# A change to a kernel

A Trainium2 kernel in raw Bass for eight cores. Each change is traced through the code before it is run; then its result is given, and at the end why.

## The inputs

From the reference program:

~~~python
D_MODEL = 1024
BATCH = 1
SEQ = 1024
DEPTH = 2
CHUNK = 64
N_EVEN = (DEPTH + 1) // 2
N_ODD = DEPTH // 2
D_FF = 4 * D_MODEL
RMS_EPS = 1e-6
RET_WIDTH = D_MODEL // 2
RET_HEADS = 4
RET_HEAD_DIM = RET_WIDTH // RET_HEADS
RET_ROPE_BASE = 10000.0
GN_EPS = 1e-5
POOL_WIDTH = D_MODEL - RET_WIDTH
POOL_WINDOWS = (2, 4, 8, 16)
POOL_GROUPS = len(POOL_WINDOWS)
POOL_GROUP_DIM = POOL_WIDTH // POOL_GROUPS
AB_IN_WIDTH = 4 * RET_WIDTH + POOL_WIDTH
AB_OUT_WIDTH = RET_WIDTH + POOL_WIDTH
ATT_HEADS = 16
ATT_HEAD_DIM = D_MODEL // ATT_HEADS
LEFT_CHUNKS = 8
BAND = (LEFT_CHUNKS + 1) * CHUNK
REL_CLIP = 128
N_REL = 2 * REL_CLIP + 1
NEG_INF = -1e30
kernel_name = "hybrid_retention_pool_chunkattn_trunk"
_drawn_inputs = setup_inputs
def setup_inputs(seed: int = 0) -> dict:
    key = jax.random.key(seed)
    ks = jax.random.split(key, 16)
    f32 = jnp.float32
    def nrm(k, shape, scale):
        return jax.random.normal(k, shape, f32) * scale
    return {
        "x": nrm(ks[0], (BATCH, SEQ, D_MODEL), 1.0),
        "mix_norm": 1.0 + nrm(ks[1], (DEPTH, D_MODEL), 0.05),
        "ffn_norm": 1.0 + nrm(ks[2], (DEPTH, D_MODEL), 0.05),
        "w_ffn_in": nrm(ks[3], (DEPTH, D_MODEL, D_FF), D_MODEL ** -0.5),
        "w_ffn_out": nrm(ks[4], (DEPTH, D_FF, D_MODEL), D_FF ** -0.5),
        "ab_w_in": nrm(ks[5], (N_EVEN, D_MODEL, AB_IN_WIDTH), D_MODEL ** -0.5),
        "ab_gn_gain": 1.0 + nrm(ks[6], (N_EVEN, RET_WIDTH), 0.05),
        "ab_w_pool": nrm(ks[7], (N_EVEN, POOL_GROUPS, POOL_GROUP_DIM, POOL_GROUP_DIM), POOL_GROUP_DIM ** -0.5),
        "ab_pool_scale": 1.0 + nrm(ks[8], (N_EVEN, POOL_WIDTH), 0.1),
        "ab_w_out": nrm(ks[9], (N_EVEN, AB_OUT_WIDTH, D_MODEL), AB_OUT_WIDTH ** -0.5),
        "c_w_qkv": nrm(ks[10], (N_ODD, D_MODEL, 3 * D_MODEL), D_MODEL ** -0.5),
        "c_rel_bias": nrm(ks[11], (N_ODD, ATT_HEADS, N_REL), 0.5),
        "c_w_out": nrm(ks[12], (N_ODD, D_MODEL, D_MODEL), D_MODEL ** -0.5),
        "final_norm": 1.0 + nrm(ks[13], (D_MODEL,), 0.05),
    }
def setup_inputs(seed=0):
    import zlib
    import numpy as np
    out = dict(_drawn_inputs(seed))
    spreads = {}
    factors = {'ab_gn_gain': 2.897, 'c_rel_bias': 2.669}
    for name, (base, spread) in spreads.items():
        noise = np.random.default_rng([zlib.crc32(name.encode()), seed]).standard_normal(out[name].shape)
        drawn = base * np.exp(spread * noise) if base else spread * noise
        out[name] = __import__('jax').numpy.asarray(drawn.astype(out[name].dtype))
    for name, factor in factors.items():
        out[name] = (out[name] * factor).astype(out[name].dtype)
    return out
~~~

## The kernel

This version passes the check below. Parts that the changes do not touch are left out, as marked.

~~~python
from contextlib import ExitStack
import concourse.bass as bass
from concourse import mybir
CORES = 8
P = 128
D = 1024
S = 1024
KT = D // P
OWN = S // CORES
CHUNK = 64
BACK = 8 * CHUNK
WIN = BACK + OWN
PRE = S - WIN
WB, PB = WIN // P, PRE // P
HW = WIN // 2
BANK = 512
# ... lines 17 to 19 left out
HALO = max(POOL_WINDOWS)
EDGE = max(POOL_WINDOWS)
FB = 4
PAIRS = 8
DH = 64
# ... lines 25 to 33 left out
KB = PB + WB - 1
# ... lines 35 to 38 left out
U_MLP0 = U_OUT0 + KT
# ... lines 40 to 44 left out
U_BACK1 = U_IN1 + KT * FB
N_UNITS = U_BACK1 + KT * FB
# ... lines 47 to 50 left out
PARTS = ((0, BANK), (BANK, BANK // 2), (BANK + BANK // 2, BANK // 2))
# ... lines 52 to 54 left out
IN1 = [(j, p) for js in ((0, 1), *((j,) for j in range(2, 2 * FB))) for ps in ((0, 1), (2, 3)) for j in js for p in ps]
IN1_END = [max(n for n, (i, _) in enumerate(IN1) if i == j) for j in range(2 * FB)]
HIDDEN_TURN, HIDDEN_HI = 4, 5
C_K0 = 0
# ... lines 59 to 75 stand in the diff
T_GN = T_ID + P
T_PS = T_GN + RET_HEADS
T_CNT = T_PS + GROUPS
T_KD = T_CNT + GROUPS * WB * EDGE
# ... lines 80 to 85 left out
class Chain:
    def __init__(self, eng, sem):
        self.eng, self.sem, self.k = eng, sem, 0
    def link(self, ins):
        ins.then_inc(self.sem, 1)
        self.k += 1
        self.eng.wait_ge(self.sem, self.k)
# ... lines 93 to 96 left out
def places(first, more, skip_up=False):
# ... lines 98 to 110 left out
        place, before, times = free.pop(0)
# ... lines 112 to 120 left out
def halves(x):
    return x.rearrange("p (c n) -> p c n", c=2)
def trunk(nc, weights, x_in, gains_in, small, rot, decay, w_pool, bias_in, gain_in, out):
    with ExitStack() as ctx:
        def sb(name, shape, dt=F32):
            return ctx.enter_context(nc.sbuf_tensor(name, shape, dt))
        def sem(name):
            return ctx.enter_context(nc.semaphore(name))
# ... lines 129 to 133 left out
        X = sb("X", [P, KT, WIN])
        g_at = place()
        G_hi = sb("G_hi", [P, KT, HALO + WIN], F32R)
        G_lo = sb("G_lo", [P, KT, HALO + WIN], F32R)
        a_at = place()
        A_hi = sb("A_hi", [P, KT, WIN], F32R)
        A_lo = sb("A_lo", [P, KT, WIN], F32R)
        raw = sb("raw", [P, RAW, D])
        W_hi = sb("W_hi", [P, SLOTS, D], F32R)
        W_lo = sb("W_lo", [P, SLOTS, D], F32R)
        R = sb("R", [P, S])
        T = sb("T", [P, T_ALL])
        gains = sb("gains", [P, 4 * KT])
        warm = sb("warm", [P, P])
        eps = sb("eps", [P, 2])
        WP = sb("WP", [P, GROUPS * P])
        R_tok = sb("R_tok", [P, PB + WB])
        ss_tok = sb("ss_tok", [P, PB + WB])
        sd_tok = sb("sd_tok", [P, PB + WB])
        KD = sb("KD", [P, RET_HEADS * KB])
        v_sum = sb("v_sum", [P, (PB + WB) * RET_HEADS])
        row = sb("row", [P, 4 * 2 * PAIRS])
        stat = sb("stat", [P, 8])
        gn_stat = sb("gn_stat", [P, 3 * WB + 1])
# ... lines 158 to 164 stand in the diff
            return M[:, at:at + n]
        ident = T[:, T_ID:T_ID + P]
        Gp_hi = alias("Gp_hi", [P, KT, PRE], F32R, a_at)
        Gp_lo = alias("Gp_lo", [P, KT, PRE], F32R, a_at + 4 * KT * PRE)
        Xf = X[:, :, :].rearrange("p k n -> p (k n)")
# ... lines 170 to 173 left out
        kp = alias("kp", [P, PRE], F32, a_at + 4 * (WIN * (KT + 3) + KB * P))[:, :]
        state = [a_lo(f"state{h}", k, WB * P) for h, k in enumerate((5, 2, 6, 7))]
        cos, sin = m(0, S), m(1024, S)
        kT = [m(2048 + WIN * h, WIN) for h in range(RET_HEADS)]
        TR = m(4608, S)
        qT, q_dec, gate, sg, O, sq, probs = (m(5632 + WIN * i, WIN) for i in range(7))
        XP = m(5632, KT * PRE).rearrange("p (k n) -> p k n", k=KT)
        dec = m(10112, RET_HEADS * 2 * P)
        HWIN = HALO + WIN
        tok, summed = m(11136, HWIN), [m(11792, HWIN), TR[:, 0:HWIN]]
        pooled_y = m(12448, WIN)
        SQ = [TR, m(11136, S)]
        T_hi = alias("T_hi", [P, 3, PAIRS_FB, HW], F32R, m_at)
        T_lo = alias("T_lo", [P, 3, PAIRS_FB, HW], F32R, m_at + 4 * 3 * PAIRS_FB * HW)
# ... lines 188 to 194 stand in the diff
        ks_at = a_at + 4 * WB * D
        K_s = [[alias(f"K_s{i}{a}", [P, WIN], F32R, ks_at + 4 * WIN * (2 * i + a)) for a in (0, 1)] for i in (0, 1)]
        K_lo = [alias(f"K_lo{i}", [P, WIN], F32R, ks_at + 4 * WIN * (4 + i)) for i in (0, 1)]
        XT = m(0, D)
# ... lines 199 to 233 left out
        def product_w(x, lo):
            at = BANK * (HALF_SPLIT[x][0] % 2)
            return (W_hi, W_lo)[lo][:, HALF_SPLIT[x][0] // 2, at:at + BANK]
        def blocks4(x):
            return x.rearrange("p (m c) -> p m c", c=P)
        def product_raw(fb, j, name):
            u1, u2 = up_units(fb, j)
            if name == "M5":
                return blocks4(sum5[:, :])
            return raw_quarter(u2 if name in ("M7", "M4") else u1, name in ("M2", "M3", "M4"))
        def up_units(fb, j):
            u = U_MLP0 + 2 * KT * fb + 2 * j
            return u, u + 1
        def up_bank(j, of):
            return ((4, 5, 6), (7, 2, 3))[j % 2][of]
        def up_ps(j, of):
            return PS[:, up_bank(j, of), 0:HW]
        def w_part(u, lo):
            n = SPLIT[u][0]
            if n < SLOTS:
                return (W_hi, W_lo)[lo][:, n, :]
            n -= SLOTS
            if n < IN_G_SLOTS:
                return (in_g_hi, in_g_lo)[lo][:, n, :]
            return more[n - IN_G_SLOTS][lo][:, :]
        raw_landed = [sem(f"raw_landed{i}") for i in range(RAW + IN_X + IN_G + ONCE)]
# ... lines 260 to 266 stand in the diff
        dec_landed, wp_landed = sem("dec_landed"), sem("wp_landed")
        g_hi, g_ready, sq_ready, ss_added = sem("g_hi"), sem("g_ready"), sem("sq_ready"), sem("ss_added")
        stat_done, ss_ready, sd_ready, inv_ready = sem("stat_done"), sem("ss_ready"), sem("sd_ready"), sem("inv_ready")
        spread_done, r_ready = sem("spread_done"), sem("r_ready")
# ... lines 271 to 279 left out
        a_hi, a_ready = sem("a_hi"), sem("a_ready")
# ... lines 281 to 284 left out
        bias_landed = [sem(f"bias_landed{i}") for i in range(NBIAS)]
        s_done, negm_ready, exp_done, share_ready = sem("s_done"), sem("negm_ready"), sem("exp_done"), sem("share_ready")
        pt_done, pt_ready, o_done, o_ready = sem("pt_done"), sem("pt_ready"), sem("o_done"), sem("o_ready")
        ot_done, at_hi, at_ready = sem("ot_done"), sem("at_hi"), sem("at_ready")
# ... lines 289 to 296 stand in the diff
            sem("t_made"), sem("t_hi"), sem("t2_ready"), sem("t3_ready"), sem("t4_ready"))
        n_turned, n_hi, n_ready = sem("n_turned"), sem("n_hi"), sem("n_ready")
        h_relued, h_squared, h_turned = sem("h_relued"), sem("h_squared"), sem("h_turned")
        h_hi, h_ready = sem("h_hi"), sem("h_ready")
# ... lines 301 to 306 left out
        def window_of(c):
            return PS[:, pair_of(c):pair_of(c) + 2, 0:HW]
# ... lines 309 to 311 left out
        def o_ps(n):
            return PS[:, 5, HW:HW + DH] if n % 2 == 0 else PS[:, 7, P:P + DH] if n < 2 * PAIRS - 3 else PS[:, 3, 0:DH]
# ... lines 314 to 320 left out
        def _(sp):
            def unit(u):
                place, before = LAND[u]
                if before is not None and is_up(before):
                    fb, n = divmod(before - U_MLP0, 2 * KT)
                    sp.wait_ge(up_ready, PRODUCTS * fb + AT[n // 2, ("M3", "M4")[n % 2]] + 1)
# ... lines 327 to 333 left out
            for k in range(KT):
                if k == 0:
                    sp.dma_start(raw[:, 0, 0:BANK], weights[0, :, 0:BANK]).then_inc(first_landed, 16)
                sp.dma_start(XP[:, k, :], x_in[k, :, 0:PRE]).then_inc(xp_landed[k], 16)
                sp.dma_start(X[:, k, :], x_in[k, :, PRE:S]).then_inc(x_landed[k], 16)
# ... lines 339 to 344 left out
            for half, cols in enumerate((slice(0, Y_CUT), slice(Y_CUT, D))):
                sp.wait_ge(y_ready[half], 1)
                sp.dma_start(out[:, cols], Y[:, cols]).then_inc(out_landed, 16)
            sp.wait_ge(out_landed, 32)
        @block.gpsimd
        def _(pool):
            pool.wait_ge(x_landed[KT - 1], 16)
            pool.dma_start(T[:, :], small).then_inc(const_landed, 16)
            pool.dma_start(M[:, 0:2 * S], rot).then_inc(rot_landed, 16)
            pool.dma_start(WP[:, :], w_pool).then_inc(wp_landed, 16)
# ... lines 355 to 361 stand in the diff
                    pool.wait_ge(negm_ready, n - NBIAS + 1)
                elif n == NBIAS - 1:
                    pool.wait_ge(xt_copied, 2)
# ... lines 365 to 368 left out
        def _(pe):
            def passes(u, hi, lo):
                return (w_part(u, 0), hi), (w_part(u, 0), lo), (w_part(u, 1), hi)
            def col_unit(u, c, hi, lo, first=HALO, width=HW, order=range(KT), ready=None, before={}, prior=False):
                pe.wait_ge(w_lo, whole(u + 1))
                if c < 2:
                    pe.wait_ge(v_read, 5 + c)
                else:
                    pe.wait_ge(unit_read, c - 1)
                for n, k in enumerate(order):
                    if n in before:
                        before[n]()
                    if ready is not None:
                        pe.wait_ge(*ready(k))
                    for i, (w, x) in enumerate(passes(u, hi, lo)):
                        for half in (0, 1):
                            last = pe.matmul(PS[:, pair_of(c) + half, 0:width], w[:, P * k:P * (k + 1)],
                                             x[:, k, first + width * half:first + width * (half + 1)],
                                             start=(n == 0 and i == 0), stop=(n == KT - 1 and i == 2))
                        if prior:
                            x = Gp_hi if x is hi else Gp_lo
                            last = pe.matmul(PS[:, 4 + c % 2, 0:PRE], w[:, P * k:P * (k + 1)], x[:, k, :],
                                             start=(n == 0 and i == 0), stop=(n == KT - 1 and i == 2))
                last.then_inc(unit_done, 1)
            def row_tile(to, u, kk, hi, lo, start, stop):
                cols = slice(BANK * kk, BANK * (kk + 1))
# ... lines 395 to 401 left out
            def norm_sums(v, blocks, bank=6):
                pe.wait_ge(ss_added, KT * (v + 1))
# ... lines 404 to 407 left out
            def norm_spread(v, blocks, bank=6):
                pe.wait_ge(inv_ready, v + 1)
                spread(bank * BANK, R_tok[:, 0:blocks]).then_inc(spread_done, 1)
# ... lines 411 to 415 left out
            def turn_keys(h):
# ... lines 417 to 419 left out
                for b in range(KB):
                    of = kp[:, P * b:P * (b + 1)] if b < PB else kT[h][:, P * (b - PB):P * (b - PB + 1)]
# ... lines 422 to 464 left out
            for j in range(KT // 2):
# ... lines 466 to 469 left out
                for b, kk in [(b, kk) for b in range(PB + WB) for kk in (0, 1)] if end else [
# ... lines 471 to 475 left out
                    if b < PB:
                        hi, lo = (x[:, k, P * b:P * (b + 1)] for x in (Gp_hi, Gp_lo))
                    else:
                        at = HALO + P * (b - PB)
                        hi, lo = (x[:, k, at:at + P] for x in (G_hi, G_lo))
# ... lines 481 to 485 left out
            for h in range(RET_HEADS):
# ... lines 487 to 496 left out
                col_unit(U_K0 + h, C_K0 + h, G_hi, G_lo, before=before, prior=True)
            for h in range(RET_HEADS):
# ... lines 499 to 502 left out
                col_unit(u, c, G_hi, G_lo, before=before_q)
                col_unit(u + 1, c + 1, G_hi, G_lo, before=before_g)
                retention(h)
                col_unit(u + 2, c + 2, G_hi, G_lo, first=0, width=HWIN // 2,
                         before={RET_TURN: lambda h=h: turn_retention(h)})
            def mixed(k):
                return (head_ready, k + 1) if k < RET_HEADS else (pool_ready, k - RET_HEADS + 1)
            for n in range(KT):
# ... lines 511 to 562 stand in the diff
            def turn_queries(half):
                pe.wait_ge(q1_read, half + 1)
                for g in range(PAIRS // 2):
                    at = BANK * half + P * g
                    last = pe.transpose(PS[:, 6 + half, P * g:P * (g + 1)], Q_tok[:, at:at + P], ident)
                last.then_inc(q1_turned, 1)
            def turn_own(half):
                pe.wait_ge(qs_ready, half + 1)
                for g in range(KT // 2):
                    k = KT // 2 * half + g
                    last = pe.transpose(PS[:, 6 + half, P * g:P * (g + 1)], X[:, k, BACK:WIN], ident)
                last.then_inc(x_turned, 1)
            for u, half, j in V1_UNITS:
                pe.wait_ge(w_lo, whole(u + 1))
                for b in range(WB):
                    if j == 0 and half == 0 and b == 1:
                        norm_spread(2, WB)
                    if j == 0 and half == 0 and b == 3:
                        pe.wait_ge(unit_read, C_K1 + 1)
# ... lines 582 to 603 left out
            def key_tiles(g, ks):
                u = U_K1B + g - 1
                for k in ks:
                    if k == 0:
# ... lines 608 to 610 left out
                        else:
                            pe.wait_ge(unit_read, C_K1 + g)
# ... lines 613 to 619 left out
            def out_tile(j, half, kk):
                u, k = U_OUT1 + OUT1.index((j, half)), 2 * j + kk
                pe.wait_ge(w_lo, whole(u + 1))
                pe.wait_ge(at_ready, [i for i, (_, pairs) in enumerate(TURNED) if k in pairs][0] + 1)
                if k == 0:
                    pe.wait_ge(unit_read, C_K1 + PAIRS)
# ... lines 626 to 672 left out
            def attend(g, a):
# ... lines 674 to 677 left out
                cols = slice(DH * n, DH * (n + 1))
# ... lines 679 to 760 left out
        def _(act):
            link = Chain(act, act_step).link
            def slot_free(before):
                if isinstance(before, tuple):
                    act.wait_ge(up_done, before[1] + 1)
                else:
                    act.wait_ge(unit_done, whole(before + 1))
            def split_product(x):
                j, name = ORDER[x % PRODUCTS]
                fb = x // PRODUCTS
                (u1, u2), pair = up_units(fb, j), PAIRS_FB * fb + j
                slot_free(HALF_SPLIT[x][1])
                if name == "M1":
                    act.wait_ge(raw_landed[LAND[u1][0]], 16 * landing(u1))
                elif name == "M4":
# ... lines 776 to 782 stand in the diff
                act.wait_ge(raw_landed[LAND[u][0]], 16 * landing(u))
                before = SPLIT[u][1]
                if before is not None:
                    slot_free(before)
# ... lines 787 to 792 left out
                act.copy(w_part(u, 0), landed_at(u)).then_inc(w_hi, 1)
            def square(v, k):
                if k >= 2:
                    act.wait_ge(ss_added, KT * v + k - 1)
                act.activation(SQ1[k % 2], X[:, k, :], ACT.Square).then_inc(sq_ready, 1)
            def norm_root(v, blocks):
                act.wait_ge(ss_ready, v + 1)
                act.activation(sd_tok[:, 0:blocks], ss_tok[:, 0:blocks], ACT.Sqrt, bias=eps[:, 0:1],
                               scale=1.0 / D).then_inc(sd_ready, 1)
            def norm_factor(v, width, bank=6, func=ACT.Copy):
                act.wait_ge(spread_done, v + 1)
                act.activation(R[:, 0:width], PSf[:, bank * BANK:bank * BANK + width], func).then_inc(r_ready, 1)
# ... lines 805 to 810 left out
            for k in range(KT):
                act.wait_ge(xp_landed[k], 16)
                act.activation(Gp_hi[:, k, :], XP[:, k, :], ACT.Copy, scale=gained(0, k)).then_inc(gp_hi, 1)
                act.activation(G_hi[:, k, 0:HALO], XP[:, k, PRE - HALO:PRE], ACT.Copy, scale=gained(0, k))
                act.wait_ge(x_landed[k], 16)
                act.activation(G_hi[:, k, HALO:HWIN], X[:, k, :], ACT.Copy, scale=gained(0, k)).then_inc(g_hi, 1)
# ... lines 817 to 819 left out
            for k in range(KT):
                if k >= 2:
                    act.wait_ge(ss_added, k - 1)
                act.activation(SQ[k % 2][:, 0:PRE], XP[:, k, :], ACT.Square)
                act.activation(SQ[k % 2][:, PRE:S], X[:, k, :], ACT.Square).then_inc(sq_ready, 1)
            def decay_keys(h):
# ... lines 826 to 830 left out
                for b in range(KB):
                    at = 6 * BANK + P * b
                    last = act.activation(k_tok[:, P * b:P * (b + 1)], PSf[:, at:at + P], ACT.Copy,
                                          scale=KD[:, KB * h + b:KB * h + b + 1])
# ... lines 835 to 845 left out
            def pool_split(i):
                act.wait_ge(mix_done, i + 1)
                act.activation(A_hi[:, RET_HEADS + i, :], PSf[:, 6 * BANK:6 * BANK + WIN], ACT.Copy,
                               scale=T[:, T_PS + i:T_PS + i + 1]).then_inc(pool_hi, 1)
            for h in range(RET_HEADS):
# ... lines 851 to 857 left out
                act.wait_ge(unit_read, c + 2)
# ... lines 859 to 870 left out
                act.activation(gn_stat[:, WB:2 * WB], gn_stat[:, 0:WB], ACT.Sqrt, bias=eps[:, 1:2],
                               scale=1.0 / P).then_inc(gn_sd, 1)
                act.wait_ge(gn_done, h + 1)
                act.copy(A_hi[:, h, :], O).then_inc(head_hi, 1)
# ... lines 875 to 881 left out
            for k in range(KT):
# ... lines 883 to 886 left out
                act.wait_ge(unit_read, C_OUT0 + k + 1)
                if k % 2 == 0:
                    act.activation(G_hi[:, k, HALO:HALO + HW], X[:, k, 0:HW], ACT.Copy, scale=g).then_inc(first_hi, 1)
                    act.wait_ge(diff_made, m + 1)
                    act.activation(G_hi[:, k, HALO + HW:HWIN], diff, ACT.Copy, scale=g).then_inc(first_hi, 1)
                    if m:
                        act.wait_ge(t_made, 3 * m)
                    act.activation(diff_g, diff, ACT.Copy, scale=g).then_inc(diff_scaled, 1)
                else:
                    act.activation(b22_g, X[:, k, HW:WIN], ACT.Copy, scale=g).then_inc(b22_scaled, 1)
                    for i in range(3):
                        act.wait_ge(t_made, 3 * m + i + 1)
                        act.copy(T_hi[:, i, m, :], t_sum[i]).then_inc(t_hi, 1)
                        if i == 0:
# ... lines 901 to 910 stand in the diff
                for i, (j, name) in enumerate(ORDER):
                    pair = PAIRS_FB * fb + j
                    if i and i + EARLY < PRODUCTS:
# ... lines 914 to 937 stand in the diff
                tile_hi(fb, KT - 2)
                tile_hi(fb, KT - 1)
                u = U_MLP0 + 2 * KT * fb + KT
                for k in range(KT):
                    ahead(u, k)
                    if fb == FB - 1:
                        act.wait_ge(x_made, k + 1)
                        act.activation(G_hi[:, k, HALO:HWIN], X[:, k, :], ACT.Copy, scale=gained(2, k)).then_inc(g_hi, 1)
# ... lines 946 to 949 left out
            def copy_queries(half):
                act.wait_ge(q1_turned, half + 1)
                for a in (0, 1):
                    own = slice(DH * a, DH * (a + 1))
# ... lines 954 to 956 left out
            def copy_own(half):
                act.wait_ge(x_turned, half + 1)
                act.copy(XT[:, BANK * half:BANK * (half + 1)], PS[:, 6 + half, :]).then_inc(xt_copied, 1)
            def keys_hi(g):
                act.wait_ge(unit_read, C_K1 + g + 1)
# ... lines 962 to 968 left out
            for u, half, j in V1_UNITS:
# ... lines 970 to 972 left out
                if j == KT // 2 - 1:
                    for b in range(WB):
# ... lines 975 to 978 left out
                        act.activation(V1[:, b, BANK * half:BANK * (half + 1)], PS[:, value_bank(half, b), :], ACT.Copy,
                                       scale=R_tok[:, b:b + 1]).then_inc(v1_read, 1)
# ... lines 981 to 989 left out
            def copy_probs(n):
                act.wait_ge(pt_done, n + 1)
                act.copy(PT[n % 2], PT_PS).then_inc(pt_ready, 1)
            def outputs_hi(i):
                of, k = ot_ps(i)
                act.wait_ge(ot_done, i + 1)
                act.copy(AT_hi[:, k, :].rearrange("p g n -> p (g n)"), of).then_inc(at_hi, 1)
# ... lines 997 to 1032 left out
            def last_square(i):
                first, n = PARTS[i]
# ... lines 1035 to 1081 left out
        def _(dve):
            link = Chain(dve, dve_step).link
# ... lines 1084 to 1093 left out
            def add_squares(v, k, width):
                of, total = (SQ1 if v else SQ)[k % 2][:, 0:width], (SS2 if v == 2 else R)[:, 0:width]
# ... lines 1096 to 1113 left out
            def split_first(half, landed, ready):
                cols = slice(BANK * half, BANK * (half + 1))
# ... lines 1116 to 1193 left out
            def rotate_query(h):
# ... lines 1195 to 1206 left out
                dve.tensor_tensor(qT, qT, TR[:, win], ALU.add).then_inc(q_rot, 1)
# ... lines 1208 to 1210 left out
                dve.tensor_tensor(blocks(q_dec), blocks(qT), from_start.to_broadcast([P, WB, P]),
                                  ALU.mult).then_inc(q_decayed, 1)
            def pool_low(i):
                dve.wait_ge(pool_hi, i + 1)
                low(A_lo[:, RET_HEADS + i, :], PSf[:, 6 * BANK:6 * BANK + WIN], T[:, T_PS + i:T_PS + i + 1],
                    A_hi[:, RET_HEADS + i, :]).then_inc(pool_ready, 1)
            def pool_window(i):
# ... lines 1218 to 1223 left out
                while lag < w:
                    nxt, at = summed[step % 2], 2 * lag - 1
                    ins = dve.tensor_tensor(nxt[:, at:HWIN], cur[:, at:HWIN], cur[:, at - lag:HWIN - lag], ALU.add)
                    if step == 0:
                        ins.then_inc(unit_read, 1)
                        dve.wait_ge(unit_read, c + 1)
# ... lines 1230 to 1241 left out
                dve.tensor_tensor(edges(pooled_y), edges(pooled_y), edges(tok[:, HALO:HWIN]),
                                  ALU.subtract).then_inc(pooled, 1)
            for h in range(RET_HEADS):
# ... lines 1245 to 1257 left out
                dve.tensor_tensor(halves(gate), window_of(c + 1), halves(R[:, win]), ALU.mult).then_inc(unit_read, 1)
                dve.wait_ge(score_done, h + 1)
                for b in range(WB):
                    cols = slice(P * b, P * (b + 1))
                    dve.scalar_tensor_tensor(out=probs[:, cols], in0=PSf[:, 4 * BANK + P * b:4 * BANK + P * (b + 1)],
                                             scalar=R_tok[:, PB + b:PB + b + 1], in1=dec[:, 2 * P * h:P * (2 * h + 1)],
                                             op0=ALU.mult, op1=ALU.mult).then_inc(p_ready, 1)
# ... lines 1265 to 1273 left out
                dve.tensor_tensor(blocks(O), blocks(PSf[:, 6 * BANK:6 * BANK + WIN]), inverse.to_broadcast([P, WB, P]),
                                  ALU.mult).then_inc(o_scaled, 1)
                dve.wait_ge(ret_turned, h + 1)
                dve.scalar_tensor_tensor(out=O, in0=PSf[:, 4 * BANK:4 * BANK + WIN], scalar=T[:, T_GN + h:T_GN + h + 1],
                                         in1=gate, op0=ALU.mult, op1=ALU.mult).then_inc(gn_done, 1)
                dve.wait_ge(head_hi, h + 1)
                dve.tensor_tensor(A_lo[:, h, :], O, A_hi[:, h, :].bitcast(F32), ALU.subtract).then_inc(head_ready, 1)
                pool_window(h)
            def split_product(x):
                j, name = ORDER[x % PRODUCTS]
                fb = x // PRODUCTS
                pair = PAIRS_FB * fb + j
                def of(name):
                    return product_raw(fb, j, name)
                def put_sum(to, a, b):
                    dve.tensor_tensor(of(to), a, b, ALU.add).then_inc(up_sum, 1)
                if name == "M1":
                    for u in up_units(fb, j):
# ... lines 1292 to 1299 stand in the diff
                    put_sum("M6", of("M5"), of("M1"))
                elif name == "M2":
                    dve.wait_ge(up_sum, len(SUMS) * pair + 3)
                    put_sum("M3", of("M6"), of("M2"))
            def ahead(u, n):
                if n >= KT - 2 and u + KT < U_K1:
                    fb = (u + KT - U_MLP0) // (2 * KT)
                    for x in range(2 * (n - KT + 2), 2 * (n - KT + 3)):
                        split_product(PRODUCTS * fb + x)
                else:
                    split(u + n + 2)
            def sum_inputs(k):
                m, g = k // 2, gained(1, k)
                left, right = X[:, k, 0:HW], X[:, k, HW:WIN]
                dve.wait_ge(unit_read, C_OUT0 + k + 1)
                if k % 2 == 0:
                    dve.tensor_tensor(diff, left, right, ALU.subtract).then_inc(diff_made, 1)
# ... lines 1317 to 1320 left out
                    low(G_lo[:, k, HALO + HW:HWIN], diff, g, G_hi[:, k, HALO + HW:HWIN]).then_inc(first_ready, 1)
                    return
                dve.wait_ge(diff_scaled, m + 1)
                dve.scalar_tensor_tensor(out=t_sum[0], in0=right, scalar=g, in1=diff_g, op0=ALU.mult,
                                         op1=ALU.add).then_inc(t_made, 1)
                dve.wait_ge(b22_scaled, m + 1)
                dve.scalar_tensor_tensor(out=t_sum[1], in0=X[:, k - 1, HW:WIN], scalar=gained(1, k - 1), in1=b22_g,
                                         op0=ALU.mult, op1=ALU.subtract).then_inc(t_made, 1)
                dve.wait_ge(t_made, 3 * m + 1)
                dve.scalar_tensor_tensor(out=t_sum[2], in0=left, scalar=g, in1=t_sum[0], op0=ALU.mult,
                                         op1=ALU.subtract).then_inc(t_made, 1)
                for i, ready in enumerate((t2_ready, t3_ready, t4_ready)):
                    if i == 1:
                        dve.wait_ge(b2_hi, m + 1)
                        low(G_lo[:, k, HALO:HWIN], X[:, k, :], g, G_hi[:, k, HALO:HWIN]).then_inc(b2_ready, 1)
                    dve.wait_ge(t_made, 3 * m + i + 1)
                    dve.wait_ge(t_hi, 3 * m + i + 1)
                    dve.tensor_tensor(T_lo[:, i, m, :], t_sum[i], T_hi[:, i, m, :].bitcast(F32),
                                      ALU.subtract).then_inc(ready, 1)
            for k in range(KT):
# ... lines 1341 to 1347 stand in the diff
                sum_inputs(k)
                if k == KT - 1:
                    split_product(EARLY - 1)
                    split_product(EARLY)
                add_squares(1, k, WIN)
            def tile_lo(fb, n):
                dve.wait_ge(a_hi, KT * fb + n + 1)
                dve.tensor_tensor(A_lo[:, n, :], (c1, c2)[n % 2][n // 2 % 2], A_hi[:, n, :].bitcast(F32),
                                  ALU.subtract).then_inc(a_ready, 1)
            for fb in range(FB):
# ... lines 1358 to 1397 stand in the diff
                        dve.wait_ge(r_ready, 2)
                    dve.wait_ge(unit_done, whole(u + k + 1))
                    dve.tensor_tensor(halves(scaled[k % 2]), window_of(c + k), halves(R[:, 0:WIN]),
                                      ALU.mult).then_inc(unit_read, 1)
                    dve.wait_ge(unit_read, c + k + 1)
                    last = dve.tensor_tensor(X[:, k, :], X[:, k, :], scaled[k % 2], ALU.add)
                    if fb == FB - 1:
                        last.then_inc(x_made, 1)
                        dve.wait_ge(x_made, k + 1)
                        dve.wait_ge(g_hi, KT + k + 1)
                        low(G_lo[:, k, HALO:HWIN], X[:, k, :], gained(2, k), G_hi[:, k, HALO:HWIN]).then_inc(g_ready, 1)
                        add_squares(2, k, WIN)
            def keys_in(g):
# ... lines 1411 to 1413 left out
                dve.tensor_tensor(halves(K_in), PS[:, 0:2, 0:HW], halves(R[:, 0:WIN]), ALU.mult).then_inc(unit_read, 1)
            def keys_split(g):
                dve.wait_ge(k1_hi, g + 1)
                dve.wait_ge(unit_read, C_K1 + g + 1)
# ... lines 1418 to 1436 left out
            for u, half, j in V1_UNITS:
# ... lines 1438 to 1443 left out
                if j == KT // 2 - 1:
                    dve.wait_ge(unit_done, whole(u + 2))
                    dve.tensor_scalar(Q_tok[:, BANK * half:BANK * (half + 1)], PS[:, 6 + half, :], R_tok[:, WB - 1:WB],
                                      DH ** -0.5, ALU.mult, ALU.mult).then_inc(q1_read, 1)
            def biased(n):
# ... lines 1449 to 1451 left out
                dve.tensor_tensor_reduce(halves(prob[n % 4]), PS[:, 2 + 2 * a:4 + 2 * a, 0:HW], halves(bias[n % NBIAS]), -1.0,
                                         3.0e38, ALU.add, ALU.min, row[:, n:n + 1]).then_inc(negm_ready, 1)
            def output(n):
                dve.wait_ge(o_done, n + 1)
                dve.wait_ge(share_ready, n // 2 + 1)
                dve.tensor_scalar(O_tok[:, DH * n:DH * (n + 1)], o_ps(n), row[:, 32 + n:33 + n], None,
                                  ALU.mult).then_inc(o_ready, 1)
# ... lines 1459 to 1461 left out
            def outputs_lo(i):
                of, k = ot_ps(i)
                dve.wait_ge(at_hi, i + 1)
                dve.tensor_tensor(AT_lo[:, k, :].rearrange("p g n -> p (g n)"), of,
                                  AT_hi[:, k, :].rearrange("p g n -> p (g n)").bitcast(F32),
                                  ALU.subtract).then_inc(at_ready, 1)
# ... lines 1468 to 1501 left out
            def residual(half):
                cols = slice(BANK * half, BANK * (half + 1))
                dve.wait_ge(unit_done, whole(U_OUT1 + OUT1.index((KT // 2 - 1, half)) + 1))
                dve.tensor_tensor(XT[:, cols], XT[:, cols], PS[:, half, :], ALU.add).then_inc(xt_added, 1)
            def residual_last(half):
                dve.wait_ge(unit_done, whole(U_BACK1 + KT * FB // 2 * (half + 1)))
                for i in LAST_PARTS[half]:
                    first, n = PARTS[i]
# ... lines 1510 to 1513 left out
                for i in LAST_PARTS[half]:
                    first, n = PARTS[i]
# ... lines 1516 to 1584 left out
def kernel(x, mix_norm, ffn_norm, w_ffn_in, w_ffn_out, ab_w_in, ab_gn_gain, ab_w_pool, ab_pool_scale, ab_w_out,
# ... lines 1586 to 1606 left out
    for fb in range(FB):
        cols = slice(fb * D, (fb + 1) * D)
# ... lines 1609 to 1659 left out
~~~

## The check

Each version is built for the chip and then run in the instruction-level simulator with its race detector on. The run must end, and the outputs must be finite and agree with the reference within bounds. A version can fail by a data race, a semaphore race, a deadlock, NaN or inf, wrong values, a read of memory that it has not written, or a refusal by the build. The simulator fills memory that was never written with NaN and refuses most reads of bytes that still belong to an earlier tile.

## Change 1, to the kernel above

~~~diff
--- before.py
+++ after.py
@@ -59,17 +59,19 @@
 C_HEAD = C_K0 + RET_HEADS
 C_OUT0 = C_HEAD + 3 * RET_HEADS
 C_MLP0 = C_OUT0 + KT
-C_K1 = C_MLP0 + 2 * KT * FB
+C_K1 = C_MLP0 + KT * FB
 PAIRS_FB = KT // 2
 PRODUCTS = 7 * PAIRS_FB
 SUMS = ("M5", "M7", "M6", "M3")
+MINUS = ("M6", "M7", "M4")
 HALF_SLOTS = 2 * SLOTS
 EARLY = HALF_SLOTS - 1
 def product_order():
     order = []
-    for j in range(PAIRS_FB):
-        order += [(j, "M1"), (j, "M5"), (j, "M6")] + [(j - 1, "M4")] * (j > 0) + [(j, "M2"), (j, "M7"), (j, "M3")]
-    return order + [(PAIRS_FB - 1, "M4")]
+    for j in range(PAIRS_FB - 1):
+        order += [(j, "M1"), (j, "M5"), (j, "M2")] + [(j - 1, "M4")] * (j > 0) + [(j, "M6"), (j, "M3"), (j, "M7")]
+    j = PAIRS_FB - 1
+    return order + [(j, "M1"), (j, "M5"), (j - 1, "M4"), (j, "M6"), (j, "M2"), (j, "M7"), (j, "M3"), (j, "M4")]
 ORDER = product_order()
 AT = {jm: x for x, jm in enumerate(ORDER)}
 T_ID = 0
@@ -158,7 +160,7 @@
         fin = sb("fin", [P, 8])
         sum5 = sb("sum5", [P, BANK])
         m_at = place()
-        M = sb("M", [P, 13184])
+        M = sb("M", [P, 13440])
         PS = ctx.enter_context(nc.psum_tensor("PS", [P, 8, BANK], F32))
         PSf = PS[:, :, :].rearrange("p b n -> p (b n)")
         def m(at, n):
@@ -188,7 +190,7 @@
         c_at = 6 * PAIRS_FB * HW
         c1 = [m(c_at + WIN * i, WIN) for i in (0, 1)]
         c2 = [m(c_at + WIN * (2 + i), WIN) for i in (0, 1)]
-        SQ1, SS2 = c1, m(0, WIN)
+        SQ1, SS2 = [m(12160 + WIN * i, WIN) for i in (0, 1)], m(0, WIN)
         scaled = [m(c_at + WIN * (4 + i), WIN) for i in (0, 1)]
         diff, diff_g, b22_g, *t_sum = (m(c_at + WIN * 4 + HW * i, HW) for i in range(6))
         V1 = alias("V1", [P, WB, D], F32, a_at)
@@ -260,7 +262,7 @@
         w_hi, w_lo, unit_done, unit_read = sem("w_hi"), sem("w_lo"), sem("unit_done"), sem("unit_read")
         x_landed = [sem(f"x_landed{i}") for i in range(KT)]
         xp_landed = [sem(f"xp_landed{i}") for i in range(KT)]
-        x_again = [sem(f"x_again{i}") for i in range(KT)]
+        x_again = [sem(f"x_again{i}") for i in (0, 1)]
         const_landed, const_set, rot_landed = sem("const_landed"), sem("const_set"), sem("rot_landed")
         gains_landed, first_landed, first_lo = sem("gains_landed"), sem("first_landed"), sem("first_lo")
         gp_hi, gp_ready = sem("gp_hi"), sem("gp_ready")
@@ -289,8 +291,8 @@
         xt_added, xt_sq, xt_sd, xt_inv, xg_ready = (
             sem("xt_added"), sem("xt_sq"), sem("xt_sd"), sem("xt_inv"), sem("xg_ready"))
         up_hi, up_ready, up_done, up_sum = sem("up_hi"), sem("up_ready"), sem("up_done"), sem("up_sum")
-        q_kept, c11_read, u_made, v_made = sem("q_kept"), sem("c11_read"), sem("u_made"), sem("v_made")
-        c22_made, x_made = sem("c22_made"), sem("x_made")
+        q_kept, r_kept, u_kept, q_read = sem("q_kept"), sem("r_kept"), sem("u_kept"), sem("q_read")
+        c12_made, c22_made, c21_made, x_made = sem("c12_made"), sem("c22_made"), sem("c21_made"), sem("x_made")
         diff_made, first_hi, first_ready = sem("diff_made"), sem("first_hi"), sem("first_ready")
         diff_scaled, b22_scaled, b2_hi, b2_ready = sem("diff_scaled"), sem("b22_scaled"), sem("b2_hi"), sem("b2_ready")
         t_made, t_hi, t2_ready, t3_ready, t4_ready = (
@@ -355,7 +357,7 @@
             pool.dma_start(dec, decay).then_inc(dec_landed, 16)
             pool.wait_ge(pv_done, WB * RET_HEADS)
             for k in range(KT):
-                pool.dma_start(X[:, k, :], x_in[k, :, PRE:S]).then_inc(x_again[k], 16)
+                pool.dma_start(X[:, k, :], x_in[k, :, PRE:S]).then_inc(x_again[k // 4], 16)
             pool.wait_ge(r_ready, 3)
             for n in range(2 * PAIRS):
                 if n >= NBIAS:
@@ -511,52 +513,66 @@
                 col_unit(U_OUT0 + n, C_OUT0 + n, A_hi, A_lo, first=0, order=(0, 1, 2, 4, 5, 6, 3, 7),
                          ready=mixed if n == 0 else None, before={4: lambda: pool_product(GROUPS - 1)} if n == 0 else {})
             t1, t2 = slice(HALO, HALO + HW), slice(HALO + HW, HWIN)
-            def product(fb, j, name, bank, start, hi, lo, ready=None):
+            def product(fb, j, name, bank, start, of, ready=None):
                 x = PRODUCTS * fb + AT[j, name]
                 pe.wait_ge(up_ready, x + 1)
                 for m in range(PAIRS_FB):
                     if ready is not None and fb == 0 and j == 0:
                         pe.wait_ge(ready, m + 1)
-                    for i, (w, b) in enumerate(((0, hi(m)), (0, lo(m)), (1, hi(m)))):
+                    hi, lo = of(m)
+                    for i, (w, b) in enumerate(((0, hi), (0, lo), (1, hi))):
                         last = pe.matmul(up_ps(j, bank), product_w(x, w)[:, P * m:P * (m + 1)], b,
                                          start=start and m == 0 and i == 0, stop=(m == PAIRS_FB - 1 and i == 2),
                                          skip_group_check=True)
                 last.then_inc(up_done, 1)
-            def up_m4(fb, j):
-                pe.wait_ge(c22_made, PAIRS_FB * fb + j + 1)
-                product(fb, j, "M4", 2, False, lambda m: T_hi[:, 2, m, :], lambda m: T_lo[:, 2, m, :], t4_ready)
+            def left(k):
+                return G_hi[:, k, t1], G_lo[:, k, t1]
+            def right(k):
+                return G_hi[:, k, t2], G_lo[:, k, t2]
+            def summed(i, m):
+                return T_hi[:, i, m, :], T_lo[:, i, m, :]
             for fb in range(FB):
-                for j in range(PAIRS_FB):
+                for j, name in ORDER:
                     pair = PAIRS_FB * fb + j
-                    c = C_MLP0 + 2 * KT * fb + 2 * j
-                    if j >= 2:
-                        pe.wait_ge(c11_read, pair - 1)
-                    product(fb, j, "M1", 0, True, lambda m: G_hi[:, 2 * m, t1], lambda m: G_lo[:, 2 * m, t1], first_ready)
-                    if j:
-                        pe.wait_ge(unit_read, c - 2 if j == 1 else c - 3)
-                    product(fb, j, "M5", 1, True, lambda m: G_hi[:, 2 * m, t2], lambda m: G_lo[:, 2 * m, t2], first_ready)
-                    if j >= 2:
-                        pe.wait_ge(unit_read, c - 2)
-                    product(fb, j, "M6", 2, True, lambda m: T_hi[:, 0, m, :], lambda m: T_lo[:, 0, m, :], t2_ready)
-                    if j:
-                        up_m4(fb, j - 1)
-                    pe.wait_ge(q_kept, pair + 1)
-                    product(fb, j, "M2", 0, False, lambda m: G_hi[:, 2 * m + 1, t1], lambda m: G_lo[:, 2 * m + 1, t1],
-                            b2_ready)
-                    pe.wait_ge(u_made, pair + 1)
-                    product(fb, j, "M7", 2, False, lambda m: T_hi[:, 1, m, :], lambda m: T_lo[:, 1, m, :], t3_ready)
-                    pe.wait_ge(v_made, pair + 1)
-                    product(fb, j, "M3", 1, False, lambda m: G_hi[:, 2 * m + 1, t2], lambda m: G_lo[:, 2 * m + 1, t2])
-                    if fb == 0 and j == 0:
+                    c = C_MLP0 + KT * fb
+                    if name == "M1":
+                        if j >= 2:
+                            pe.wait_ge(c21_made, pair - 1)
+                        product(fb, j, name, 0, True, lambda m: left(2 * m), first_ready)
+                    if name == "M5":
+                        if j == 1:
+                            pe.wait_ge(unit_read, c)
+                        if j >= 2:
+                            pe.wait_ge(c12_made, pair - 1)
+                        product(fb, j, name, 2, True, lambda m: right(2 * m), first_ready)
+                    if name == "M2":
+                        if j >= 2:
+                            pe.wait_ge(q_read, pair - 1)
+                        product(fb, j, name, 1, True, lambda m: left(2 * m + 1), b2_ready)
+                    if name == "M6":
+                        pe.wait_ge(q_kept, pair + 1)
+                        product(fb, j, name, 0, False, lambda m: summed(0, m), t2_ready)
+                    if name == "M3":
+                        pe.wait_ge(r_kept, pair + 1)
+                        product(fb, j, name, 2, False, lambda m: right(2 * m + 1))
+                    if name == "M7":
+                        pe.wait_ge(u_kept, pair + 1)
+                        product(fb, j, name, 0, False, lambda m: summed(1, m), t3_ready)
+                    if name == "M4":
+                        pe.wait_ge(c22_made, pair + 1)
+                        product(fb, j, name, 0, False, lambda m: summed(2, m), t4_ready)
+                    if fb == 0 and (j, name) == (0, "M7"):
                         norm_sums(1, WB, bank=0)
-                    if fb == 0 and j == 1:
+                    if fb == 0 and (j, name) == (1, "M7"):
                         norm_spread(1, WB, bank=0)
-                up_m4(fb, PAIRS_FB - 1)
                 if fb == 0:
                     pe.wait_ge(r_ready, 2)
+                pe.wait_ge(c12_made, PAIRS_FB * (fb + 1))
+                pe.wait_ge(q_read, PAIRS_FB * (fb + 1))
+                pe.wait_ge(c21_made, PAIRS_FB * (fb + 1))
                 for n in range(KT):
                     i = 2 * KT * fb + KT + n
-                    col_unit(U_MLP0 + i, C_MLP0 + i, A_hi, A_lo, first=0,
+                    col_unit(U_MLP0 + i, C_MLP0 + KT * fb + n, A_hi, A_lo, first=0,
                              ready=(lambda k, fb=fb: (a_ready, KT * fb + k + 1)) if n == 0 else None)
             col_unit(U_K1, C_K1, G_hi, G_lo, ready=lambda k: (g_ready, KT + k + 1))
             norm_sums(2, WB)
@@ -776,7 +792,8 @@
                     act.wait_ge(raw_landed[LAND[u2][0]], 16 * landing(u2))
                 elif name in SUMS:
                     act.wait_ge(up_sum, len(SUMS) * pair + SUMS.index(name) + 1)
-                act.copy(blocks4(product_w(x, 0)), product_raw(fb, j, name)).then_inc(up_hi, 1)
+                act.activation(blocks4(product_w(x, 0)), product_raw(fb, j, name), ACT.Copy,
+                               scale=-1.0 if name in MINUS else 1.0).then_inc(up_hi, 1)
             def split(u):
                 if u >= N_UNITS:
                     return
@@ -901,10 +918,15 @@
                             act.activation(G_hi[:, k, HALO:HWIN], X[:, k, :], ACT.Copy, scale=g).then_inc(b2_hi, 1)
                 square(1, k)
             def tile_hi(fb, n):
-                c_tile = (c1, c2)[n % 2][n // 2 % 2]
-                act.wait_ge(unit_read, C_MLP0 + 2 * KT * fb + n + 1)
-                cols = slice(0, WIN) if n % 2 else slice(HW, WIN)
-                link(act.activation(c_tile[:, cols], c_tile[:, cols], ACT.Relu))
+                pair, c_tile = PAIRS_FB * fb + n // 2, (c1, c2)[n % 2][n // 2 % 2]
+                if n % 2 == 0:
+                    act.wait_ge(q_read, pair + 1)
+                    act.wait_ge(c12_made, pair + 1)
+                    link(act.activation(c_tile, c_tile, ACT.Relu))
+                else:
+                    act.wait_ge(c22_made, pair + 1)
+                    act.wait_ge(c21_made, pair + 1)
+                    link(act.activation(c_tile[:, HW:WIN], c_tile[:, HW:WIN], ACT.Relu, scale=-1.0))
                 link(act.activation(c_tile, c_tile, ACT.Square))
                 act.copy(A_hi[:, n, :], c_tile).then_inc(a_hi, 1)
             for fb in range(FB):
@@ -914,24 +936,28 @@
                         split_product(PRODUCTS * fb + i + EARLY)
                     elif i in (PRODUCTS - 4, PRODUCTS - 2):
                         split(U_MLP0 + 2 * KT * fb + KT + (i == PRODUCTS - 2))
+                    if name not in ("M2", "M3", "M7"):
+                        act.wait_ge(up_done, PRODUCTS * fb + i + 1)
                     if name == "M1":
                         if j >= 2:
-                            act.wait_ge(a_ready, KT * fb + 2 * j - 2)
-                        act.wait_ge(up_done, PRODUCTS * fb + i + 1)
-                        act.copy(c2[j % 2][:, 0:HW], up_ps(j, 0)).then_inc(q_kept, 1)
+                            act.wait_ge(a_ready, KT * fb + 2 * j - 3)
+                        act.copy(c1[j % 2][:, 0:HW], up_ps(j, 0)).then_inc(q_kept, 1)
                         if i == 0:
                             split_product(PRODUCTS * fb + EARLY - 1)
                             split_product(PRODUCTS * fb + EARLY)
                         if j:
                             tile_hi(fb, 2 * j - 2)
-                    if name == "M2":
-                        if fb == 0 and j == 0:
-                            act.wait_ge(ss_added, 2 * KT)
-                        act.wait_ge(up_done, PRODUCTS * fb + i + 1)
-                        act.activation(c1[j % 2][:, 0:HW], up_ps(j, 0), ACT.Relu).then_inc(c11_read, 1)
-                        if j:
-                            tile_hi(fb, 2 * j - 1)
-                    if fb == 0 and i == AT[1, "M6"]:
+                    if name == "M5":
+                        if j >= 2:
+                            act.wait_ge(a_ready, KT * fb + 2 * j - 2)
+                        act.copy(c2[j % 2][:, HW:WIN], up_ps(j, 2)).then_inc(r_kept, 1)
+                    if name == "M4":
+                        act.activation(c2[j % 2][:, 0:HW], up_ps(j, 0), ACT.Relu, scale=-1.0).then_inc(c21_made, 1)
+                    if name == "M6":
+                        act.copy(c1[j % 2][:, HW:WIN], up_ps(j, 0)).then_inc(u_kept, 1)
+                    if name == "M3" and j:
+                        tile_hi(fb, 2 * j - 1)
+                    if fb == 0 and i == AT[1, "M3"]:
                         norm_root(1, WB)
                     if fb == 0 and i == AT[2, "M5"]:
                         norm_factor(1, WIN, bank=0, func=ACT.Square)
@@ -1292,8 +1318,12 @@
                         dve.wait_ge(raw_landed[LAND[u][0]], 16 * landing(u))
                     put_sum("M5", of("M7"), of("M4"))
                 dve.wait_ge(up_hi, x + 1)
-                dve.tensor_tensor(blocks4(product_w(x, 1)), of(name), blocks4(product_w(x, 0)).bitcast(F32),
-                                  ALU.subtract).then_inc(up_ready, 1)
+                hi, lo = blocks4(product_w(x, 0)).bitcast(F32), blocks4(product_w(x, 1))
+                if name in MINUS:
+                    dve.scalar_tensor_tensor(out=lo, in0=of(name), scalar=-1.0, in1=hi, op0=ALU.mult,
+                                             op1=ALU.subtract).then_inc(up_ready, 1)
+                else:
+                    dve.tensor_tensor(lo, of(name), hi, ALU.subtract).then_inc(up_ready, 1)
                 if name == "M1":
                     put_sum("M7", of("M7"), of("M1"))
                     dve.wait_ge(up_sum, len(SUMS) * pair + 2)
@@ -1341,7 +1371,7 @@
                 ahead(U_OUT0, k)
                 if k == 0:
                     pool_low(GROUPS - 1)
-                dve.wait_ge(x_again[k], 16)
+                dve.wait_ge(x_again[k // 4], 4 * 16)
                 dve.wait_ge(unit_done, whole(U_OUT0 + k + 1))
                 dve.tensor_tensor(halves(X[:, k, :]), halves(X[:, k, :]), window_of(C_OUT0 + k),
                                   ALU.add).then_inc(unit_read, 1)
@@ -1358,40 +1388,36 @@
                 for i, (j, name) in enumerate(ORDER):
                     pair = PAIRS_FB * fb + j
                     c11, c12 = halves(c1[j % 2])[:, 0], halves(c1[j % 2])[:, 1]
-                    c21, c22 = halves(c2[j % 2])[:, 0], halves(c2[j % 2])[:, 1]
-                    if name not in ("M1", "M2"):
+                    c22 = halves(c2[j % 2])[:, 1]
+                    if name in ("M2", "M3", "M7"):
                         dve.wait_ge(up_done, PRODUCTS * fb + i + 1)
-                    if name == "M5":
+                    if name == "M2":
                         dve.wait_ge(q_kept, pair + 1)
-                        dve.tensor_tensor(c22, c21, up_ps(j, 1), ALU.add).then_inc(v_made, 1)
-                    if name == "M6":
-                        dve.tensor_tensor(c12, c21, up_ps(j, 2), ALU.subtract).then_inc(u_made, 1)
+                        dve.tensor_tensor(c11, c11, up_ps(j, 1), ALU.add).then_inc(q_read, 1)
                         if j:
                             tile_lo(fb, 2 * j - 2)
-                    if name == "M7":
-                        dve.wait_ge(v_made, pair + 1)
-                        dve.tensor_tensor(c22, up_ps(j, 2), c22, ALU.subtract).then_inc(c22_made, 1)
                     if name == "M3":
-                        dve.wait_ge(u_made, pair + 1)
-                        dve.tensor_tensor(c12, c12, up_ps(j, 1), ALU.add).then_inc(unit_read, 1)
+                        dve.wait_ge(u_kept, pair + 1)
+                        dve.tensor_tensor(c12, c12, up_ps(j, 2), ALU.add).then_inc(c12_made, 1)
                         if j:
                             tile_lo(fb, 2 * j - 1)
-                    if name == "M4":
-                        dve.tensor_tensor(c21, up_ps(j, 2), c21, ALU.subtract).then_inc(unit_read, 1)
+                    if name == "M7":
+                        dve.wait_ge(r_kept, pair + 1)
+                        dve.tensor_tensor(c22, c22, up_ps(j, 0), ALU.add).then_inc(c22_made, 1)
                     if i == 0 and fb:
                         split_product(PRODUCTS * fb + EARLY - 1)
                     if i + EARLY < PRODUCTS and (i or fb):
                         split_product(PRODUCTS * fb + i + EARLY)
                     elif i in (PRODUCTS - 4, PRODUCTS - 2):
                         split(U_MLP0 + 2 * KT * fb + KT + (i == PRODUCTS - 2))
-                    if fb == 0 and i == AT[1, "M5"]:
+                    if fb == 0 and i == AT[1, "M2"]:
                         token_sums(1, WB, bank=0)
-                    if fb == 0 and i == AT[1, "M2"]:
+                    if fb == 0 and i == AT[1, "M7"] - 1:
                         dve.wait_ge(sd_ready, 2)
                         dve.reciprocal(R_tok[:, 0:WB], sd_tok[:, 0:WB]).then_inc(inv_ready, 1)
                 tile_lo(fb, KT - 2)
                 tile_lo(fb, KT - 1)
-                u, c = U_MLP0 + 2 * KT * fb + KT, C_MLP0 + 2 * KT * fb + KT
+                u, c = U_MLP0 + 2 * KT * fb + KT, C_MLP0 + KT * fb
                 for k in range(KT):
                     ahead(u, k)
                     if fb == 0 and k == 0:
~~~

### Trace

1. Hunks in order.
   - Constants: `C_K1` becomes `C_MLP0 + KT * FB`; `MINUS` is new; `product_order` changes.
   - `M` grows from 13184 to 13440 floats; `SQ1` moves to 12160.
   - `x_again` becomes two semaphores; the DMAs and the DVE wait follow.
   - Product semaphores are replaced: new `r_kept`, `u_kept`, `q_read`, `c12_made`, `c21_made`; gone `c11_read`, `u_made`, `v_made`.
   - PE: new bank roles and waits for the seven products; down units use `C_MLP0 + KT*fb + n`.
   - Act: negated copies, new `tile_hi`, new evacuations of c1/c2.
   - DVE: negated low parts, new evacuations, moved norm steps.

2. Counts. C_HEAD=4, C_OUT0=16, C_MLP0=24, C_K1=56 (was 88). Up pairs no longer raise `unit_read`; each fb raises it 8 times, in the down loop. After fb=0 it is 32 and after fb=3 it is 56. `col_unit` for fb=1, n=0 has c=32 and waits for 31. DVE's own wait `c + k + 1` uses the same base. K1 waits for 55. `pair_of` is left out; both old and new bases are multiples of 8, and `keys_in` reads banks 0 and 1 for C_K1 onward.

3. ORDER by hand. j=0 takes 0..5: M1 M5 M2 M6 M3 M7. j=1 takes 6..12: M1 M5 M2 M4(0) M6 M3 M7. j=2 takes 13..19. j=3 takes 20..27: M1 M5 M4(2) M6 M2 M7 M3 M4. That is 28 = PRODUCTS. Is a raw quarter replaced too soon? SP waits for M3 on the first unit, which follows M1, M2, M6 in both forms, and for M4 on the second, which follows M7. M2's split still makes M3 from M6 + M2, and M6 was made inside M1's split. `up_sum` order stays M5, M7, M6, M3.

4. Is the algebra right? Write W11, W12, W21, W22 for the raw quarters. The sums are M5=W21+W22, M7=W21+W11, M6=M5+W11, M3=M6+W12. Inputs: M5 takes B11−B12, M6 takes T2=B11−B12+B22, M7 takes B12−B22, M4 takes B21−T2.
   - Bank 0 holds M1−M6=W11·B11−(W11+W21+W22)T2, copied as U. C12=U+M5+M3: the B11 terms are W11−(W11+W21+W22)+(W21+W22)=0; the B12 terms are (W11+W21+W22)−(W21+W22)=W11; B22 gives −(W11+W21+W22)+(W11+W21+W22+W12)=W12. Correct.
   - C22' = M5 + bank 0 − M7: B11 gives 0; B12 gives (W11+W21+W22)−(W21+W22)−(W21+W11) = −W21. B22 gives −(W11+W21+W22)+(W21+W11) = −W22. So it is −C22, and `tile_hi` uses Relu with scale −1.
   - Then −M4 adds −W22(B21−T2): B22 becomes −W22+W22=0, B12 gives (W11+W21+W22)−(W21+W11)−W22=0, B11 gives −W21, B21 gives −W22. So −C21, evacuated with `scale=-1.0`. C11 = M1+M2 directly. All four agree.

5. Negated splits. Act writes hi = −s; DVE writes (s·−1) − hi, which is the low part of −s. All operands are in SBUF. The raw sum itself is not negated, so M3's sum stays right.

6. PSUM banks. Does PE accumulate under a reader? M6 onto bank 0 waits `q_kept`; M7 waits `u_kept`; M4 waits `c22_made`, the DVE read of that bank. M3 onto bank index 2 waits `r_kept`. Reuse at j=2: M1 waits `c21_made` for pair 0, M5 `c12_made`, M2 `q_read`. At j=1, physical banks 3 and 2 belonged to OUT0's units at fb=0 and to down units after that; M5 waits `unit_read` c, all previous tiles, and M2 follows in PE order. Before the down units all three semaphores are awaited in full, and bank 7's earlier read is covered by `c22_made`. M5 now takes bank 6 early at fb=0; its pool result was read before `pool_ready`, which OUT0's n=0 awaited.

7. SBUF c1/c2. M1 at j=2 waits a_ready 1, so tile 0 (c1[0]) is finished; M5 waits 2, tile 1 (c2[0]). At fb=1, j=0 the copy follows `up_done` of a product issued after PE's wait for all eight a_ready. `tile_hi` even waits `q_read` and `c12_made`; odd waits `c22_made` and `c21_made`, also covering Act's own earlier write. DVE waits `q_kept`, `u_kept` and `r_kept` before its in-place adds.

8. The wait for `ss_added` at 16 before writing c1 is gone. Was it the guard for `SQ1 = c1`? c_at=7680, c1 ends at 8960, c2 at 10240, the six HW buffers at 12160. SQ1 occupies 12160..13440, exactly M's end. The old tenants there, `summed[0]` and `pooled_y`, finish before OUT0's first `unit_done`, and `square(1,0)` waits for `unit_read` C_OUT0+1. The later bias DMAs wait r_ready 3, after the v=2 squares. Clear of both phases. M grows only 1 KiB; the whole SBUF sum cannot be formed.

9. `x_again`: four DMAs each add 16, and DVE waits for 64, the semaphore's full total, for k//4 in 0 and 1. The Trainium skill's DMA page warns that a partial count of a shared semaphore does not identify a DMA; 64 is not partial. Pool issues all eight without waiting between them.

10. Deadlock. Act at step i first splits i+EARLY, needing product i−1 (at odd i, product i) done. PE product i needs evacuations from steps below i: M3 at 4 needs Act's M5 at 1, M7 at 5 needs Act's M6 at 3, last M4 at 27 needs DVE's M7 at 25. DVE's `tile_lo` at M3 needs Act's `tile_hi` in the same step, which of DVE needs only earlier steps. M2 at fb=0 needs `b2_ready` 4, produced in `sum_inputs(7)` before DVE's EARLY splits. These waits progress.

11. Norm steps at fb=0: PE sums after index 5, DVE `token_sums` at 8, Act root at 11, DVE reciprocal at 11, PE spread after 12, Act factor at 14. DVE waits at 11 on Act's same step; Act needs there only `ss_ready` from 8 and product 10. In order. PE's local `summed` hides the outer list only in PE's function; a PE use of the list is not printed.

12. The riskiest access is the moved SQ1 together with the dropped `ss_added` wait, and the 12160 boundary with `unit_read` closes it. The accumulated, mid-read bank 0 is closed by `q_kept`, `u_kept` and `c22_made`. No fault follows from the printed lines; the forecast is a pass, with residual doubt on omitted lines and SBUF space.

Verdict before the run: it passes the check (chance of passing: 83 in 100).

### Result

The version passed the check. It also gave the right result on a Trainium2 chip.

## Why change 1 passed

A near version deadlocked:

~~~text
DeadlockException: Deadlock detected!
simulate(): machine quiescent with 8 timeline(s) still parked — deadlock:
  Core 0: ACT waits for DVE, DVE waits for ACT.
  Core 0: ACT is stuck at I-7617 (TensorCopy, kernel.py:946): ss_added (Sem149) is 15 and must be >= 16. DVE I-9570 (TensorTensor, kernel.py:1129) would add 1, but comes 3 instructions after I-9565, where DVE is stuck; 8 more instructions would add to it.
  Core 0: DVE is stuck at I-9565 (TensorTensor, kernel.py:1328): up_hi (Sem214) is 4 and must be >= 5. ACT I-7620 (Activation, kernel.py:795) would add 1, but comes 2 instructions after I-7617, where ACT is stuck; 107 more instructions would add to it.
[cut]
~~~

From that version to this one:

~~~diff
--- before.py
+++ after.py
@@ -161,5 +161,5 @@
         sum5 = sb("sum5", [P, BANK])
         m_at = place()
-        M = sb("M", [P, 13184])
+        M = sb("M", [P, 13440])
         PS = ctx.enter_context(nc.psum_tensor("PS", [P, 8, BANK], F32))
         PSf = PS[:, :, :].rearrange("p b n -> p (b n)")
@@ -191,5 +191,5 @@
         c1 = [m(c_at + WIN * i, WIN) for i in (0, 1)]
         c2 = [m(c_at + WIN * (2 + i), WIN) for i in (0, 1)]
-        SQ1, SS2 = c1, m(0, WIN)
+        SQ1, SS2 = [m(12160 + WIN * i, WIN) for i in (0, 1)], m(0, WIN)
         scaled = [m(c_at + WIN * (4 + i), WIN) for i in (0, 1)]
         diff, diff_g, b22_g, *t_sum = (m(c_at + WIN * 4 + HW * i, HW) for i in range(6))
@@ -940,6 +940,4 @@
                         act.wait_ge(up_done, PRODUCTS * fb + i + 1)
                     if name == "M1":
-                        if fb == 0 and j < 2:
-                            act.wait_ge(ss_added, 2 * KT)
                         if j >= 2:
                             act.wait_ge(a_ready, KT * fb + 2 * j - 3)
~~~

The tightest place is the start of the first MLP block. Before the change, Act's first write to `c1` came at M2, after M1's `q_kept` copy and after `split_product(EARLY - 1)` and `split_product(EARLY)`, so `ss_added` 16 could be awaited there although `SQ1` was `c1`. Now M1 itself writes `c1`, ahead of those splits.

The near version kept `SQ1 = c1` and put `act.wait_ge(ss_added, 2 * KT)` before that copy. DVE traces its two EARLY splits before `add_squares(1, k, WIN)` at k = 7. Its message shows the cycle: the ACT TensorCopy sees `ss_added` 15 and needs 16. DVE's I-9570 would add it, but DVE is stuck at I-9565, where `up_hi` is 4 and must be 5. ACT I-7620 would raise `up_hi`, behind the stuck copy.

This version moves the squares: `SQ1` is `[m(12160 + WIN * i, WIN) for i in (0, 1)]`, floats 12160 to 13440 of the enlarged `M`, past the last HW buffer. M1's copy then touches no byte that DVE still adds from, and the wait can go. For ACT and DVE accesses in SBUF, as here, overlap with a write needs an ordering; disjoint bytes need none. That rule and the cycle come from the code and the message. PE's norm sums still wait for `ss_added`. The chip run is reported as correct.

The trace in hindsight. The forecast was right. Step 8 decided it: it tied the dropped wait to `SQ1 = c1` and bounded the new buffers at 12160 and 13440. It did not notice that keeping the wait would deadlock, and step 10 left `add_squares` after the EARLY splits unexamined. Step 11 is false: "Act needs there only `ss_ready` from 8 and product 10". At index 11 `tile_hi(0, 1)` comes first and also waits for `c22_made` 1, from DVE's M7 at index 5, and `c21_made` 1, from Act's M4 at index 9. Step 6 assigned banks to down units, and step 10 used slot frees, from lines left out. The pass settles the doubt over SBUF space and those omitted lines for this run.

To carry over. When a reordered evacuation writes a shared scratch buffer earlier, check whether the wait guarding its old reader can still be met there, given what that reader's engine must do first; otherwise check that the reader's buffer has moved to disjoint bytes.
